# Two-layer transformer trunk: mixed attention, SwiGLU and gated embeddings, 512 tokens

A Trainium2 kernel in Tile, and a series of changes to it. Each change is traced through the code, then its result is given.

The kernel keeps 512 token rows of width 1024 in `x_rows` and runs two layers, each an attention mixer, a SwiGLU feed-forward and a gated embedding. Matrix products split operands into a rounded high part and a low remainder; `mm3` issues three matmuls per product. In `swiglu`, `up` forms one 128-row hidden block at a time. The generator `down` takes four blocks and multiplies them with `w2` as 2 x 2 blocks in seven products, some added straight into `x`, the others kept in `sums` until `flush`; the last six blocks are multiplied plainly. Tiles come from tagged slots, and semaphores derived from each tile's reads and writes order the engines and DMAs.

## The inputs

The reference program's inputs, by name, type and shape:

~~~text
x: float32 [1, 512, 1024]
p: float32 [2, 1, 512, 256]
a_w_in: float32 [1, 1024, 2080]
a_q_norm: float32 [1, 256]
a_w_uq: float32 [1, 256, 768]
a_kv_norm: float32 [1, 256]
a_w_ukv: float32 [1, 256, 1024]
a_w_out: float32 [1, 1024, 1024]
c_w_in: float32 [1, 1024, 3088]
c_b_f: float32 [1, 16]
c_w_out: float32 [1, 1024, 1024]
ffn_w1: float32 [2, 1024, 2816]
ffn_w3: float32 [2, 1024, 2816]
ffn_w2: float32 [2, 2816, 1024]
ln1_g: float32 [2, 1024]
ln1_b: float32 [2, 1024]
ln2_g: float32 [2, 1024]
ln2_b: float32 [2, 1024]
ple_w_proj: float32 [2, 256, 1024]
ple_w_gate: float32 [2, 1024, 1024]
ple_b_gate: float32 [2, 1024]
~~~

## The kernel

This version passes the check below. Parts that the changes do not touch are left out, as marked.

~~~python
from contextlib import ExitStack
import concourse.bass as bass
import concourse.tile as tile
from concourse import mybir
from concourse._compat import with_exitstack
from concourse.masks import make_identity
F32 = mybir.dt.float32
F32R = mybir.dt.float32r
AF = mybir.ActivationFunctionType
ALU = mybir.AluOpType
AX = mybir.AxisListType
P = 128
LINE = 32
S = 512
NT = S // P
D = 1024
KT = D // P
DEPTH = 2
ALPHA = (2.0 * DEPTH) ** 0.25
LN_EPS = 1e-5
RMS_EPS = 1e-6
LAT = 256
NOPE = 64
ROPE = 32
HR = ROPE // 2
MLA_H = 8
MLA_SCALE = float((NOPE + ROPE) ** -0.5)
SB_H = 8
FOX_H = 16
HD = 64
QK_SCALE = HD ** -0.5
DFF = 2816
NEG = -1.0e30
SOFT_CAP = 60.0
QOFF = [0, 128, 384, 768]
WIDE = 1536
AHEAD = 0
HALF = S // 2
GROUPS = 4
@with_exitstack
def trunk(ctx: ExitStack, tc: tile.TileContext, a, out):
    nc = tc.nc
    def pool(name, bufs, **kw):
        return ctx.enter_context(tc.tile_pool(name=name, bufs=bufs, **kw))
# ... lines 45 to 48 left out
    psum = pool("psum", 1, space=bass.MemoryType.PSUM)
    acts, dve, gps = nc.scalar, nc.vector, nc.gpsimd
    def temp(name, dtype=F32):
        return act.tile([P, S], dtype, tag="tmp", bufs=4, name=name)
    def wide(name, dtype=F32):
        return act.tile([P, WIDE], dtype, tag="pr", bufs=2, name=name)
    def spare(name, dtype=F32):
        return act.tile([P, D], dtype, tag="pl", bufs=4, name=name)
    def quad(name, dtype=F32R):
        return act.tile([P, 4, S], dtype, tag="qk", bufs=3, name=name)
    def row_tile(name, dtype=F32):
        return act.tile([P, D], dtype, tag="v", bufs=8, name=name)
    def small(n, name):
        return act.tile([P, n], F32, tag="small", bufs=12, name=name, padded_shape=[P, 16])
    def bank(tag, bufs):
        return lambda name: psum.tile([P, S], F32, tag=tag, bufs=bufs, name=name)
    ps_at, ps_o, ps_pq = bank("at", 4), bank("o", 2), bank("pq", 2)
    identr, mask_fox, mask_sb, neg_ones, neg_tri = (
        const.tile([P, P], F32R, name=n) for n in ("identr", "mask_fox", "mask_sb", "neg_ones", "neg_tri"))
    ident = identr.bitcast(F32)
    def make_constants():
        raw = [temp("scratch") for _ in range(2)]
        room = [t[:, n * P:(n + 1) * P] for t in raw for n in range(2)]
        make_identity(nc, room[0])
        nc.gpsimd.memset(room[1], 0.0)
# ... lines 74 to 76 left out
        nc.gpsimd.memset(room[3], -1.0)
        acts.copy(neg_ones, room[3])
        nc.gpsimd.affine_select(room[3], room[3], [[-1, P]], ALU.is_ge, 0.0, 0, 1)
        for o, v in ((identr, room[0]), (mask_sb, room[2]), (neg_tri, room[3]), (mask_fox, room[1])):
            acts.copy(o, v)
    columns = const.tile([P, LINE], F32, name="columns")
    minus_half = columns[:, 0:1]
    nc.gpsimd.memset(minus_half, -0.5)
    xTh = const.tile([P, KT, S], F32R, name="xTh")
    xTl = const.tile([P, KT, S], F32R, name="xTl")
    x_rows = const.tile([P, NT, D], F32, name="x")
    x = [x_rows[:, t, :] for t in range(NT)]
    def split(hi, lo, src, scale=1.0, eng=None):
        if isinstance(scale, float) and scale == 1.0:
            nc.scalar.copy(hi, src)
            (eng or nc.vector).tensor_tensor(lo, src, hi.bitcast(F32), ALU.subtract)
        else:
            nc.scalar.mul(hi, src, scale)
            nc.vector.scalar_tensor_tensor(lo, src, scale, hi.bitcast(F32), ALU.mult, ALU.subtract)
    DENSE = (acts,), (dve, dve, gps)
    STICK = (acts, dve), (gps,)
    MLA = (acts, dve), (gps,)
    FOX = (acts,), (gps,)
    engines, count = [DENSE], [0]
    def wload(src, n, m):
        hi = wpool.tile([P, D], F32R, tag="hi", name="whi")
        lo = wpool.tile([P, D], F32R, tag="lo", name="wlo")
        for c in range(0, n * m, S):
            end = min(c + S, n * m)
            raw = wpool.tile([P, S], F32, tag="raw", bufs=3, name="wraw")[:, 0:end - c]
            nc.sync.dma_start(raw, src[:, c:end])
            count[0] += 1
            eng_hi, eng_lo = (v[count[0] % len(v)] for v in engines[0])
            (eng_hi.copy if eng_hi is acts else eng_hi.tensor_copy)(hi[:, c:end], raw)
            eng_lo.tensor_tensor(lo[:, c:end], raw, hi[:, c:end].bitcast(F32), ALU.subtract)
        return [t[:, 0:n * m].rearrange("p (n m) -> p n m", n=n) for t in (hi, lo)]
    def mm3(o, lhs, rhs, first, last):
        nc.tensor.matmul(o, lhsT=lhs[0], rhs=rhs[1], start=first, stop=False)
        nc.tensor.matmul(o, lhsT=lhs[0], rhs=rhs[0], start=False, stop=False)
        nc.tensor.matmul(o, lhsT=lhs[1], rhs=rhs[0], start=False, stop=last)
    def both(t, f):
        return (f(t[0]), f(t[1]))
    def row_piece(w, k):
        return wload(w[k * P:(k + 1) * P, :], 1, D)
    xT = (xTh, xTl)
    def blk(t):
        return slice(t * P, (t + 1) * P)
    def x_block(k, t):
        return both(xT, lambda v: v[:, k, blk(t)])
    def x_all(k):
        return both(xT, lambda v: v[:, k, :])
    def transpose_x(t, ps_of):
        for half in range(2):
            pt = ps_of("ps_xt").rearrange("p (k q) -> p k q", k=4)
            for k in range(4):
                nc.tensor.transpose(pt[:, k, :], x[t][:, blk(half * 4 + k)], ident)
            ks = slice(half * 4, half * 4 + 4)
            split(xTh[:, ks, blk(t)], xTl[:, ks, blk(t)], pt)
    def broadcast(t, vec):
        nc.gpsimd.dma_start(t, vec.rearrange("(o n) -> o n", o=1).broadcast_to([P, D]))
        return t
    def power(o, base, e):
        nc.gpsimd.tensor_tensor(o, base, e, ALU.pow)
    def layer_norm(t, sums, g, b):
        room = quad("ln", F32).rearrange("p (c h) s -> p c (h s)", c=2)
        xg, dump = room[:, 0], room[:, 1]
        neg_mean, ss, ve, rstd = (small(1, n) for n in ("neg_mean", "ss", "ve", "rstd"))
        nc.vector.tensor_scalar(neg_mean, sums[0], sums[1], -1.0 / D, ALU.add, ALU.mult)
        nc.scalar.activation(dump, x[t], AF.Square, bias=neg_mean, accum_out=ss)
        nc.vector.scalar_tensor_tensor(xg, x[t], neg_mean, g, ALU.add, ALU.mult)
# ... lines 147 to 149 left out
        dve.scalar_tensor_tensor(x[t][:, :cut], xg[:, :cut], rstd, b[:, :cut], ALU.mult, ALU.add)
        acts.mul(x[t][:, cut:], xg[:, cut:], rstd)
        gps.tensor_tensor(x[t][:, cut:], x[t][:, cut:], b[:, cut:], ALU.add)
    def accumulate(t, half, ps, first, total=None):
        xs = x[t][:, half * S:(half + 1) * S]
        if first:
            nc.vector.scalar_tensor_tensor(xs, xs, ALPHA, ps, ALU.mult, ALU.add)
        elif total is not None:
            nc.vector.scalar_tensor_tensor(xs, xs, 1.0, ps, ALU.mult, ALU.add, accum_out=total)
        else:
            nc.vector.tensor_tensor(xs, xs, ps, ALU.add)
    def row_weights(w, rows):
        pieces = [row_piece(w, r) for r in rows]
        return lambda i, half: both(pieces[i], lambda v: v[:, 0, half * S:(half + 1) * S])
    def project_block(t, lhs, w, first, ps_of, sums=(None, None), halves=(0, 1)):
        n = len(lhs)
        for half in halves:
            ps = ps_of("ps_y")
            for i in range(n):
                mm3(ps, both(lhs[i], lambda v: v[:, blk(t)]), w(i, half), i == 0, i == n - 1)
            accumulate(t, half, ps, first, sums[half])
            yield 640 * n
    def store_values(ps):
        vt = row_tile("val", F32R)
        vv = vt.rearrange("p (h c d) -> p h c d", h=8, c=2)
        split(vv[:, :, 0], vv[:, :, 1], ps.rearrange("p (h d) -> p h d", h=8))
        return vt
    def store_part(vals, t, part, ps):
        if part % 2 == 0:
            vals[t, part // 2] = row_tile("val", F32R)
        vv = vals[t, part // 2].rearrange("p (h c d) -> p h c d", h=8, c=2)[:, 4 * (part % 2):4 * (part % 2) + 4]
        split(vv[:, :, 0], vv[:, :, 1], ps[:, 0:2 * P].rearrange("p (h d) -> p h d", h=4))
    def x_values(vals, part, src, ps_of, more=None):
        m = 2 * P + (more.shape[-1] if more is not None else 0)
        per = D // m
        pieces = [wload(src[:, k * m:min(k + per, KT) * m], min(per, KT - k), m) for k in range(0, KT, per)]
        yield 0
        for t in range(NT):
            ps = ps_of("ps_v")
            for k in range(KT):
                mm3(ps[:, 0:m], x_block(k, t), both(pieces[k // per], lambda v: v[:, k % per, :]), k == 0, k == KT - 1)
            if more is not None:
                nc.vector.tensor_copy(more[:, t, :], ps[:, 2 * P:m])
            store_part(vals, t, part, ps)
            yield 2560
    class Fill:
        def __init__(self):
            self.items, self.done, self.owed, self.primed = [], set(), 0.0, set()
        def add(self, name, gen, after=()):
            self.items.append((name, gen, set(after)))
        def step(self):
            ready = [n for n, (_, _, after) in enumerate(self.items) if after <= self.done]
            if not ready:
                return None
            for n in ready[:1 + AHEAD]:
                name, gen, after = self.items[n]
                if id(gen) not in self.primed:
                    self.primed.add(id(gen))
                    next(gen)
            name, gen, _ = self.items[ready[0]]
            cost = next(gen, None)
            if cost is None:
                self.done.add(name)
                del self.items[ready[0]]
                return 0
            return cost
        def run(self, ns):
            self.owed += ns
            while self.owed > 0:
                cost = self.step()
                if cost is None:
                    self.owed = 0
                    return
                self.owed -= cost
        def need(self, name):
            while name not in self.done:
                assert self.step() is not None, name
    def first_steps(gen, n):
        for _ in range(n):
            yield next(gen)
    def spread(emb):
        between, after = [2, 2, 2, 1], [0, 0, 0, 1]
        return [lambda t, n=n, end=end: [None for _ in zip(range(n[t]), emb)] if t < end else list(emb)
                for n, end in ((between, NT), (after, NT - 1))]
    low_keys = {}
    def project_qk(dst, hp, i, src, kind, twice, both_halves):
        piece = wload(src, KT, P)
        yield 0
        if i == 0:
            dst[hp] = quad("qkT")
        else:
            low_keys[kind, hp] = [act.tile([P, S], F32R, tag="pT", bufs=7, name="kl") for _ in range(1 + both_halves)]
        t = dst[hp]
        ps = ps_pq("ps_qkT")
        for k in range(KT):
            mm3(ps, both(piece, lambda v: v[:, k, :]), x_all(k), k == 0, k == KT - 1)
            if k % 2 == 1:
                yield 1280
        for j in range(2):
            own, other = slice(j * HD, (j + 1) * HD), slice((1 - j) * HD, (2 - j) * HD)
            hi, dup = t[own, 2 * i + j, :], t[other, 2 * i + j, :]
            if i == 0:
                acts.mul(hi, ps[own], QK_SCALE)
                dve.scalar_tensor_tensor(dup, ps[own], QK_SCALE, hi.bitcast(F32), ALU.mult, ALU.subtract)
            else:
                acts.copy(hi, ps[own])
                if twice[j] is gps:
                    gps.tensor_copy(dup, hi.bitcast(F32))
                else:
                    (acts.copy if twice[j] is acts else dve.tensor_copy)(dup, ps[own])
                low = low_keys[kind, hp][j if both_halves else 0]
                dve.tensor_tensor(low[own], ps[own], hi.bitcast(F32), ALU.subtract)
                if both_halves:
                    (acts.copy if j == 0 else gps.tensor_copy)(low[other], low[own].bitcast(F32))
    def qk_products(o, kind, hp, q, k, j, keys_first):
        (qt, qc, qs), (kt, kc, ks) = q, k
        low = low_keys[kind, hp]
        rows, low = (slice(0, P), low[j]) if len(low) == 2 else (slice(j * HD, (j + 1) * HD), low[0])
        passes = [(qt[rows, qc, qs], low[rows, ks]), (qt[:, qc, qs], kt[:, kc, ks])]
        for n, (qa, ka) in enumerate(passes):
            lhsT, rhs = (ka, qa) if keys_first else (qa, ka)
            nc.tensor.matmul(o, lhsT=lhsT, rhs=rhs, start=n == 0, stop=False)
    def project_out(w_out, fours, outs, first):
        lhs = [outs[2 * c + i] for c in fours for i in range(2)]
        for half in range(2):
            pieces = [wload(w_out[half, c], 2, S) for c in fours]
            if half == 0:
                yield 0
            for t in range(NT):
                yield from project_block(t, lhs, lambda i, half: both(pieces[i // 2], lambda v: v[:, i % 2, :]),
                                         first, ps_pq, halves=(half,))
    def project_out_last(w_out, fours, outs, norm, between=lambda t: None, after=lambda t: None):
        pieces = [[wload(w_out[half, c], 2, S) for c in fours] for half in range(2)]
        lhs = [outs[2 * c + i] for c in fours for i in range(2)]
        finish_rows(lhs, lambda i, half: both(pieces[half][i // 2], lambda v: v[:, i % 2, :]), False, norm, between, after)
    def finish_rows(lhs, w, first, norm, between=lambda t: None, after=lambda t: None):
        g, b = norm
        tags = [ps_at, ps_at, ps_at, ps_at, ps_pq, ps_pq, ps_at, ps_at]
        for t in range(NT):
            sums = small(1, "sum0"), small(1, "sum1")
            for _ in project_block(t, lhs, w, first, lambda name: tags.pop(0)(name), sums):
                pass
            layer_norm(t, sums, g, b)
        for t in range(NT):
            between(t)
            transpose_x(t, ps_o)
            after(t)
    def finish_head(both_heads, j, o_ps):
        low = temp("o_low")[0:HD, :]
        nc.scalar.copy(low, o_ps[HD:P, :])
        nc.vector.tensor_tensor(both_heads[j * HD:(j + 1) * HD, :], o_ps[0:HD, :], low, ALU.add)
    def split_pair(both_heads, room=None):
        if room is None:
            o = act.tile([P, 2, S], F32R, tag="g", bufs=3, name="oT")
        else:
            o = room[0][:, 2 * room[1]:2 * room[1] + 2, :]
        split(o[:, 0, :], o[:, 1, :], both_heads)
        return o[:, 0, :], o[:, 1, :]
    def parts_of(src, n, eng=None):
        th, tl = (act.tile([P, S], F32R, tag="pT", bufs=7, name=name)[:, :n] for name in ("pth", "ptl"))
        split(th, tl, src, eng=eng)
        return th, tl
    def add_values(o_ps, kb, pt, val, h, first, last):
        c = h * 2 * HD
        for n, t in enumerate(pt):
            nc.tensor.matmul(o_ps[:, kb * P:], lhsT=val[:, c:c + 2 * HD], rhs=t, start=first and n == 0,
                             stop=last and n == 1, skip_group_check=True)
    class Unit:
        pass
    def softmax_attention(n_pairs, head, mask, outs, fill, ns, kind, norm_engines, room):
        units = []
        for hp in range(n_pairs):
# ... lines 322 to 329 left out
        def values(u):
            h = u.h
            if u.i == 0:
                h.o_ps = ps_o("ps_o")
            add_values(h.o_ps, u.i, u.pt, h.vals(u.i), h.vh, u.i == 0, u.i == NT - 1)
        def transposes(u):
            u.ps = ps_at("ps_t")
            for qb in range(u.i, NT):
                nc.tensor.transpose(u.ps[:, blk(qb - u.i)], u.h.pr[:, QOFF[qb] + u.i * P:QOFF[qb] + (u.i + 1) * P], ident)
# ... lines 339 to 365 left out
        def normalise(u):
            h, qb = u.h, u.i
            pq = h.pr[:, QOFF[qb]:QOFF[qb] + u.n]
            rs = small(1, "rs")
            nc.vector.reciprocal(rs, h.sm[:, qb:qb + 1])
            if norm_engines[qb] is acts:
                acts.mul(pq, pq, rs)
            else:
                norm_engines[qb].tensor_scalar(pq, pq, rs, None, ALU.mult)
        def finish(h):
            if h.j == 0:
                pair_out[h.hp] = temp("o")
            finish_head(pair_out[h.hp], h.j, h.o_ps)
            if h.j == 1:
                outs[h.hp] = split_pair(pair_out.pop(h.hp), room.get(h.hp))
                fill.done.add(("out" + "_" + kind, h.hp))
        def at(i):
            return units[i] if 0 <= i < len(units) else None
# ... lines 384 to 401 left out
    def stick_attention(n_pairs, pair, vals, outs, fill, ns, kind, room):
# ... lines 403 to 412 left out
        def scores(u):
            if u.kb == NT - 1 and u.j == 0:
                pair_out["qk", u.hp] = pair(u.hp)
            qk = pair_out["qk", u.hp]
            u.z = ps_at("ps_z")
            qk_products(u.z[:, :u.n], "b", u.hp, (qk, u.j, slice(u.kb * P, S)), (qk, 2 + u.j, blk(u.kb)), u.j, True)
            nc.tensor.matmul(u.z[:, 0:P], lhsT=identr, rhs=mask_sb, start=False, stop=True)
            if u.kb == 0 and u.j == 1:
                fill.done.add(("scores" + "_" + kind, u.hp))
        def later(u):
            mms = [(neg_ones, v, u.n - n) for n, parts in u.h.later for v in parts]
            mms += [(neg_tri, u.sh, 0), (neg_tri, u.sl, 0)]
            u.h.later.append((u.n, (u.sh, u.sl)))
            for i, (w, rhs, c) in enumerate(mms):
                nc.tensor.matmul(u.z[:, c:u.n], lhsT=w, rhs=rhs, start=False, stop=i == len(mms) - 1,
                                 skip_group_check=True)
        def values(u):
            h = u.h
            if u.kb == NT - 1:
                h.o_ps = ps_o("ps_o")
                nc.vector.memset(h.o_ps, 0.0)
            add_values(h.o_ps, u.kb, u.pt, vals[u.kb, 0], 2 * u.hp + u.j, False, u.kb == 0)
        def finish(u):
            if u.j == 0:
                pair_out[u.hp] = temp("o")
            finish_head(pair_out[u.hp], u.j, u.h.o_ps)
            if u.j == 1:
                outs[u.hp] = split_pair(pair_out.pop(u.hp), room.get(u.hp))
                fill.done.add(("out" + "_" + kind, u.hp))
        def at(i):
            return units[i] if 0 <= i < len(units) else None
        for i in range(-1, len(units) + 3):
            A, B, C = at(i + 1), at(i), at(i - 2)
# ... lines 446 to 462 left out
            if A:
# ... lines 464 to 469 left out
                else:
                    A.sh, A.sl = (act.tile([P, S], F32R, tag="pT", bufs=7, name=n) for n in ("sph", "spl"))
            if A:
                split(A.sh, A.sl, A.s, eng=dve if A.kb < 2 else gps)
            if C and C.kb == 0:
                finish(C)
            fill.run(ns(i))
            yield
    def embedding(i, e):
        ph, pl = [spare(n, F32R) for n in ("pTh", "pTl")]
        pT = [(ph[:, k * S:(k + 1) * S], pl[:, k * S:(k + 1) * S]) for k in range(2)]
        w = [row_piece(a["ple_w_proj"][i], k) for k in range(2)]
        yield 0
        for half in range(2):
            pin = temp("pin")
            nc.sync.dma_start(pin, a["pT"][i, half * P:(half + 1) * P, :])
            split(pT[half][0], pT[half][1], pin)
            yield 0
        for t in range(NT):
            et = row_tile("emb")
            e.append(et)
            for half in range(2):
                ps = ps_pq("ps_e")
                for k in range(2):
                    mm3(ps, both(pT[k], lambda v: v[:, blk(t)]),
                        both(w[k], lambda v: v[:, 0, half * S:(half + 1) * S]), k == 0, k == 1)
                nc.scalar.copy(et[:, half * S:(half + 1) * S], ps)
                yield 1280
    def gate(i, e, w, done):
        bg = broadcast(spare("bgate"), a["ple_b_gate"][i])
        pieces = [wload(w[0, c], 2, S) for c in range(4)]
        def block(t, half, cuts=1):
            ps = ps_at("ps_g")
            n = S // cuts
            for c in range(cuts):
                cs = slice(c * n, (c + 1) * n)
                hs = slice(half * S + c * n, half * S + (c + 1) * n)
                for k in range(KT):
                    mm3(ps[:, cs], x_block(k, t), both(pieces[k // 2], lambda v: v[:, k % 2, cs]), k == 0, k == KT - 1)
                s = temp("sg")[:, cs]
                nc.vector.tensor_tensor(s, ps[:, cs], bg[:, hs], ALU.add)
                nc.scalar.activation(s, s, AF.Sigmoid)
                nc.vector.tensor_tensor(s, s, e[t][:, hs], ALU.mult)
                nc.vector.tensor_tensor(x[t][:, hs], x[t][:, hs], s, ALU.add)
                if i == DEPTH - 1:
                    nc.sync.dma_start(out[0, blk(t), hs], x[t][:, hs])
            done(t, half)
        def rest():
            pieces[:] = [wload(w[1, c], 2, S) for c in range(4)]
            for t in range(NT):
                block(t, 1, 2 if i == DEPTH - 1 and t == NT - 1 else 1)
        return lambda t: block(t, 0), rest
    def swiglu(i, finish):
        w1, w3, w2 = a["ffn_w1"][i], a["ffn_w3"][i], a["ffn_w2"][i]
        nf = DFF // P
        def up(f, g, cuts=1):
            pieces = [wload(w[f], KT, P) for w in (w1, w3)]
            hps = [ps_at("ps_h") for _ in pieces]
            n = S // cuts
            for c in range(cuts):
                cs = slice(c * n, (c + 1) * n)
                for piece, ps in zip(pieces, hps):
                    for k in range(KT):
                        mm3(ps[:, cs], both(piece, lambda v: v[:, k, :]), both(xT, lambda v: v[:, k, cs]),
                            k == 0, k == KT - 1)
            s = temp("silu")
            nc.scalar.activation(s, hps[0], AF.Silu)
            g(s, hps[1])
        def as_parts(g):
            def put(s, h):
                nc.vector.tensor_tensor(s, s, h, ALU.mult)
                split(g[0], g[1], s)
            return put
        def as_block(halves, p, k):
            def put(s, h):
                for n, half in enumerate(halves):
                    fs = slice(n * HALF, (n + 1) * HALF)
                    nc.vector.tensor_tensor(half[:, p, k, :], s[:, fs], h[:, fs], ALU.mult)
            return put
        sums = {}
        def down(f0, halves):
            first = f0 == 0
            raw = []
            for p in range(2):
                t = quad("w2raw", F32)
                nc.sync.dma_start(t.rearrange("p (k j) c -> p k (j c)", k=2),
                                  w2[(f0 + 2 * p) * P:(f0 + 2 * p + 2) * P, :].rearrange("(k p) c -> p k c", k=2))
                raw.append(t)
            B = [[halves[i][:, :, k, :] for i in range(2)] for k in range(2)]
            def W(j, k):
                return [t[:, 2 * k + j, :] for t in raw]
            s3, s1 = ([wide(n)[:, q * S:(q + 1) * S] for q in range(2)] for n in ("s3", "s1"))
            n1, n2, n3, n4 = (temp(n).rearrange("p (q s) -> p q s", q=2) for n in ("n1", "n2", "n3", "n4"))
            def add(o, a, b, eng):
                for q in range(2):
                    eng[q].tensor_tensor(o[q], a[q], b[q], ALU.add)
            def operands(m):
                tt = dve.tensor_tensor
                ws, bs = [(W(0, 1), B[1][0]), (W(0, 0), B[0][0]), (s3, n3), (s1, n1), (s1, n2), (W(1, 1), n4),
                          (s1, B[1][1])][m]
                if m == 2:
                    add(s3, W(0, 0), W(1, 0), (dve, gps))
                    tt(n3, B[0][1], B[1][1], ALU.subtract)
                elif m == 3:
                    add(s1, W(1, 0), W(1, 1), (dve, gps))
                    tt(n1, B[0][0], B[0][1], ALU.subtract)
                elif m == 4:
                    add(s1, s1, W(0, 0), (dve, gps))
                    dve.scalar_tensor_tensor(n2, B[1][1], -1.0, n1, ALU.mult, ALU.subtract)
                elif m == 5:
                    tt(n4, n2, B[1][0], ALU.add)
                elif m == 6:
                    add(s1, s1, W(0, 1), (dve, gps))
                parts = act.tile([P, 2, S], F32R, tag="g", bufs=3, name="bparts")
                bh, bl = (parts[:, c, :].rearrange("p (q s) -> p q s", q=2) for c in range(2))
                acts.copy(bh, bs)
                dve.tensor_tensor(bl, bs, bh.bitcast(F32), ALU.subtract)
                hi = wpool.tile([P, D], F32R, tag="hi", name="whi")
                lo = wpool.tile([P, D], F32R, tag="lo", name="wlo")
                wh, wl = ([v[:, q * S:(q + 1) * S] for q in range(2)] for v in (hi, lo))
                for q in range(2):
                    acts.copy(wh[q], ws[q])
                    (dve, gps)[(q + m) % 2].tensor_tensor(wl[q], ws[q], wh[q].bitcast(F32), ALU.subtract)
                return (bh, bl), (wh, wl)
            ready = operands(0)
            for m in range(7):
                (bs, ws), ready = ready, operands(m + 1) if m < 6 else None
                for tb in range(2):
                    ps = (ps_pq, ps_o)[tb]("ps_m")
                    for q in range(2):
                        mm3(ps, both(bs, lambda v: v[:, q, blk(tb)]), both(ws, lambda v: v[q]), q == 0, q == 1)
                    if m in (0, 5, 6):
                        o = x[tb + 2 * (m == 6)][:, (m == 5) * S:(m == 5) * S + S]
                        if first:
                            dve.scalar_tensor_tensor(o, o, ALPHA, ps, ALU.mult, ALU.add)
                        else:
                            dve.tensor_tensor(o, o, ps, ALU.add)
                    else:
                        if first and tb == 0:
                            sums[m] = row_tile("acc").rearrange("p (t c) -> p t c", t=2)
                        o = sums[m][:, tb, :]
                        if first:
                            acts.copy(o, ps)
                        else:
                            dve.tensor_tensor(o, o, ps, ALU.add)
                yield
        def flush():
            q1, q7, p5, p6 = (sums[m] for m in (1, 2, 3, 4))
            h00, h01, h10, h11 = (x_rows[:, 2 * i:2 * i + 2, j * S:(j + 1) * S] for j in range(2) for i in range(2))
            dve.tensor_tensor(p6, q1, p6, ALU.add)
            gps.tensor_tensor(h00, h00, q1, ALU.add)
            dve.tensor_tensor(h10, h10, q7, ALU.add)
            dve.tensor_tensor(q7, q7, p5, ALU.subtract)
            gps.tensor_tensor(h01, h01, p5, ALU.add)
            dve.scalar_tensor_tensor(h11, h11, ALPHA, q7, ALU.mult, ALU.add)
            dve.tensor_tensor(h10, h10, p6, ALU.subtract)
            gps.tensor_tensor(h01, h01, p6, ALU.add)
            dve.tensor_tensor(h11, h11, p6, ALU.subtract)
        def down_pair(f0, gs):
            w = row_weights(w2, [f0 + j for j in range(len(gs))])
            for t in range(NT):
                for _ in project_block(t, gs, w, False, ps_pq):
                    pass
        steps = iter(())
        def after_up(n):
            for _ in zip(range(n), steps):
                pass
        plain = nf - 4 * GROUPS
        for f0 in range(0, 4 * GROUPS, 4):
            halves = [spare("gb").rearrange("p (q k s) -> p q k s", q=2, k=2) for _ in range(2)]
            for n in range(4):
                up(f0 + n, as_block(halves, n // 2, n % 2), 2 if f0 + n == 0 else 1)
                after_up(2)
            after_up(7)
            steps = down(f0, halves)
        waiting = None
        for f in range(nf - plain, nf, 2):
            group = quad("gT")
            gs = [(group[:, 2 * j, :], group[:, 2 * j + 1, :]) for j in range(2)]
            for j in range(2):
                up(f + j, as_parts(gs[j]))
                if f == nf - plain:
                    after_up(3)
            if waiting is None:
                after_up(7)
                flush()
            else:
                down_pair(*waiting)
            waiting = (f, gs)
        finish(gs, row_weights(w2, [nf - 2, nf - 1]))
    def mixer_mla_sb(norm, e):
        w_out = a["a_w_out"]
        fill = Fill()
        outs_a, outs_b = {}, {}
        lat_room = []
        qr_dram = dram.tile([2, P, S], F32, name="qr_dram")
        kr_dram = dram.tile([ROPE, S], F32, name="kr_dram")
        latT = []
        tt = nc.vector.tensor_tensor
        def latent(c):
            width = LAT if c == 0 else LAT + ROPE
            per = 4 if c == 0 else 3
            src = a["w_lat"][c]
            pieces, at = [], []
            for k0 in range(0, KT, per):
                n = min(per, KT - k0)
                pieces.append(wload(src[:, k0 * width:(k0 + n) * width], n, width))
                at += [(len(pieces) - 1, j) for j in range(n)]
            yield 0
            hi, lo = spare("lath", F32R), spare("latl", F32R)
            latT.append([(hi[:, f * S:(f + 1) * S], lo[:, f * S:(f + 1) * S]) for f in range(2)])
            if c == 0:
                lat_room.append(row_tile("kr"))
                nc.gpsimd.dma_start(lat_room[0][:, S:], a["lat_g"].rearrange("(o n) -> o n", o=1).broadcast_to([P, S]))
            gain = lat_room[0][:, S + c * LAT:S + (c + 1) * LAT]
            if c == 1:
                kr_all = lat_room[0][:, 0:S].rearrange("p (c t r) -> p c t r", c=4, t=NT)
                kr, krr, kt = kr_all[:, 0], kr_all[:, 1], kr_all[:, 2]
                rot_n = kr_all[:, 3].rearrange("p t (c r) -> p c t r", c=2)
                nc.gpsimd.dma_start(kr_all[:, 3], a["rot_n"])
# ... lines 690 to 705 left out
            def transposes(t, cn):
                ps = ps_o("ps_lt")
                for f in range(2):
                    nc.tensor.transpose(ps[:, blk(f)], cn[:, blk(f)], ident)
                o = [v.rearrange("p (f s) -> p f s", f=2)[:, :, blk(t)] for v in (hi, lo)]
                split(*o, ps[:, 0:2 * P].rearrange("p (f s) -> p f s", f=2))
            cns = []
# ... lines 713 to 757 left out
        def mla_values():
            wv = wload(a["up_v"], 2, S)
            yield 0
            for t in range(NT):
                ps = ps_pq("ps_va")
                for k in range(2):
                    mm3(ps, both(latT[1][k], lambda v: v[:, blk(t)]), both(wv, lambda v: v[:, k, :]), k == 0, k == 1)
                va.append(store_values(ps))
                yield 1280
# ... lines 767 to 784 left out
        def mla_head(hp, j):
            fill.need(("qa", hp))
            fill.need("va")
            qk = qk_a[hp]
            def scores(qb, ps):
                nc.tensor.matmul(ps[:, :(qb + 1) * P], lhsT=qk[0:100, j, blk(qb)], rhs=qk[0:100, 2 + j, 0:(qb + 1) * P],
                                 start=True, stop=True)
            return scores, None, lambda kb: va[kb], 2 * hp + j
        def sb_qk(hp):
            fill.need(("qb", hp, 1))
            if hp >= 2:
                fill.need("vb")
            return qk_b[hp]
# ... lines 798 to 812 left out
        def add_qb(hp, after=()):
            for i in range(2):
                fill.add(("qb", hp, i), project_qk(qk_b, hp, i, w_qk[i, hp], "b", (dve, dve), False), after)
# ... lines 816 to 849 left out
    def mixer_fox(norm, e):
# ... lines 851 to 854 left out
        fn = const.tile([P, NT, FOX_H], F32, name="fn")
# ... lines 856 to 871 left out
        nd_dram = dram.tile([FOX_H // 2, D], F32, name="nd_dram")
# ... lines 873 to 892 left out
        biases = {}
        engines[0] = FOX
        def key_bias(hp):
            if hp not in biases and hp < FOX_H // 2:
                biases[hp] = spare("kbias")
                nc.gpsimd.dma_start(biases[hp], nd_dram[hp:hp + 1, :].broadcast_to([P, D]))
            return biases.get(hp)
        def fox_head(hp, j):
            fill.need(("q", hp, 1))
            if hp >= 2:
                fill.need(("v", hp // 2))
            kb = key_bias(hp)[:, j * S:(j + 1) * S]
            key_bias(hp + 1)
            t = qk[hp]
            def scores(qb, ps):
                n = (qb + 1) * P
                qk_products(ps[:, :n], "f", hp, (t, j, blk(qb)), (t, 2 + j, slice(0, n)), j, False)
            h = 2 * hp + j
            return scores, lambda qb: (kb, dn[:, qb, h:h + 1]), lambda kb: vf[kb, h // 8], h % 8
        for _ in softmax_attention(8, fox_head, mask_fox, outs, fill, lambda s: 1800, "f",
                                   [gps, gps, dve, dve], {5: (xTh, 0), 6: (xTh, 1), 7: (xTh, 2)}):
            pass
        while fill.step() is not None:
            pass
        engines[0] = DENSE
        project_out_last(w_out, [3], outs, norm(), *spread(emb))
    nc.scalar.preload_act_table_set("natural_log_exp_and_others")
    for i in range(DEPTH):
        def norm_params(gname, bname):
            return [broadcast(spare(n), a[n][i]) for n in (gname, bname)]
        e = []
        mixer = mixer_mla_sb if i % 2 == 0 else mixer_fox
        mixer(lambda: norm_params("ln1_g", "ln1_b"), e)
        def done(t, half):
            if i < DEPTH - 1 and half == 1 and t > 0:
                transpose_x(t - 1, ps_o)
                if t == NT - 1:
                    transpose_x(t, ps_o)
        def finish(gs, w):
            first_half, rest = gate(i, e, a["w_gate"][i], done)
            finish_rows(gs, w, False, norm_params("ln2_g", "ln2_b"), after=first_half)
            rest()
        swiglu(i, finish)
class Both:
    def __init__(self, first, second):
        self.first, self.second = first, second
    def __getitem__(self, k):
        return self.first[k] if k < 4 else self.second[k - 4]
_INS = ["x", "p", "a_w_in", "a_q_norm", "a_w_uq", "a_kv_norm", "a_w_ukv", "a_w_out", "c_w_in", "c_b_f", "c_w_out",
        "ffn_w1", "ffn_w3", "ffn_w2", "ln1_g", "ln1_b", "ln2_g", "ln2_b", "ple_w_proj", "ple_w_gate", "ple_b_gate"]
def _rotary_tables(np):
    f = np.float32
    inv = f(1.0) / (f(10000.0) ** (np.arange(0, ROPE, 2, dtype=f) / f(ROPE)))
    ang = np.arange(S, dtype=f)[:, None] * inv[None, :].astype(f)
    cs = np.stack([np.cos(ang), np.sin(ang)]).astype(f)
    rot_t = np.ascontiguousarray(np.tile(cs.transpose(2, 0, 1), (MLA_H, 1, 1)))
    rot_n = np.ascontiguousarray(cs.reshape(2, NT, P, HR).transpose(2, 1, 0, 3).reshape(P, NT, ROPE))
    return {"rot_t": rot_t, "rot_n": rot_n}
def _chunk_rows(np):
    rows = np.zeros((NT, 4, NT, 2, 64), np.float32)
    for t in range(NT):
        rows[t, 0:2, t, 0] = NEG
        rows[t, 2:4, t, 1] = 1.0
    return {"chunk_rows": rows.reshape(NT, 4, S)}
def _laid_out(np, given):
    def columns(w, m):
        k, n = w.shape[0] // P, w.shape[1] // m
        return w.reshape(k, P, n, m).transpose(2, 1, 0, 3).reshape(n, P, k * m)
    def row_pairs(w):
        return w.reshape(4, 2, P, S).transpose(0, 2, 1, 3).reshape(4, P, 2 * S)
    def halves(w):
        return np.stack([row_pairs(w[:, h * S:(h + 1) * S]) for h in range(2)])
    out = {}
# ... lines 966 to 972 left out
    out["w_vf"] = columns(w[:, 2 * D:3 * D], 2 * P)
    first = np.concatenate([w[:, 2 * D:2 * D + 2 * P], w[:, 3 * D:]], axis=1)
    out["w_vf0"] = columns(first, 2 * P + FOX_H)[0]
    for n in ("a_w_out", "c_w_out"):
        out[n] = halves(given.pop(n)[0])
    out["w_gate"] = np.stack([halves(v) for v in given.pop("ple_w_gate")])
    for n in ("ffn_w1", "ffn_w3"):
        out[n] = np.stack([columns(v, P) for v in given.pop(n)])
# ... lines 981 to 989 left out
def kernel(**inputs):
# ... lines 991 to 1001 left out
    for n, v in given.items():
        arrays[f"in_{n}_dram"] = v
        aps[n] = nc.dram_tensor(f"in_{n}_dram", v.shape, mybir.dt.from_np(v.dtype), kind="ExternalInput").ap()
    aps["w_lat"] = [aps["w_lat0"], aps["w_lat1"]]
    shape = given["x"].shape
    o = nc.dram_tensor("out_0_dram", shape, F32, kind="ExternalOutput").ap()
# ... lines 1008 to 1012 left out
~~~

## The check

Each version is built for the chip and then run in the instruction-level simulator with its race detector on. The run must end, and the outputs must be finite and agree with the reference within bounds. A version can fail by a data race (a PSUM bank conflict among them), a semaphore race, a deadlock, NaN or inf, wrong values, a read of memory that it has not written, or a refusal by the build. The simulator fills memory that was never written with NaN and refuses most reads of bytes that still belong to an earlier tile. Tile gives a tile its slot at its first write; tiles of one tag take their slots in the order in which the code first writes them, while other ready work may be reordered; a deadlock over slots is found when the kernel is built.

## Change 1, to the kernel above

~~~diff
--- before.py
+++ after.py
@@ -598,7 +598,7 @@
                     ps = (ps_pq, ps_o)[tb]("ps_m")
                     for q in range(2):
                         mm3(ps, both(bs, lambda v: v[:, q, blk(tb)]), both(ws, lambda v: v[q]), q == 0, q == 1)
-                    if m in (0, 5, 6):
+                    if m in (1, 5, 6):
                         o = x[tb + 2 * (m == 6)][:, (m == 5) * S:(m == 5) * S + S]
                         if first:
                             dve.scalar_tensor_tensor(o, o, ALPHA, ps, ALU.mult, ALU.add)
@@ -614,7 +614,7 @@
                             dve.tensor_tensor(o, o, ps, ALU.add)
                 yield
         def flush():
-            q1, q7, p5, p6 = (sums[m] for m in (1, 2, 3, 4))
+            q1, q7, p5, p6 = (sums[m] for m in (0, 2, 3, 4))
             h00, h01, h10, h11 = (x_rows[:, 2 * i:2 * i + 2, j * S:(j + 1) * S] for j in range(2) for i in range(2))
             dve.tensor_tensor(p6, q1, p6, ALU.add)
             gps.tensor_tensor(h00, h00, q1, ALU.add)
~~~

The change accumulates the product of step `m == 1`, instead of `m == 0`, straight into `x`, and has `flush` take `q1` from `sums[0]`. Two things are to be checked: whether `operands(0)` and `operands(1)` form the products that `q1` and the direct addition into `x` stand for, and whether `sums[0]` is created at the first group and accumulated over every later group before `flush` reads it.

`operands` lists `(W(0, 1), B[1][0])` at index 0 and `(W(0, 0), B[0][0])` at index 1. With Xjk for `W(j, k)` and Yki for `B[k][i]`, step 0 forms X01·Y10 and step 1 forms X00·Y00. For m = 1 the direct target is `x[tb][:, 0:S]`, which is `h00`. So `h00` gets X00·Y00 directly and X01·Y10 as `q1`, and is complete.

`q1` also enters `p6` and through it the other three quadrants. Before `q1` is added, `h01` collects (X00+X01+X10+X11)·Y11, then `p5` = (X10+X11)·(Y00−Y01) and `p6` = (X00+X10+X11)·(Y01−Y00−Y11). These sum to X01·Y11 + X00·Y01 − X00·Y00. Only X00·Y00 cancels the last term, but `q1` is now X01·Y10. `h01` is left with X01·Y10 − X00·Y00 too much, and `h10` and `h11` with the opposite.

`sums[0]` itself is created at `f0` = 0 with `tb` = 0, filled for both `tb`, and added to in the three later groups; `after_up(7)` drains the last before `flush`. The buffer is complete but holds the wrong product for three quadrants.

Verdict: it gives wrong values.

Result: the version gave wrong values.

~~~text
output 0 (1, 512, 1024): relative error 1.847e-01 (under 2e-2 is asked for); farthest at (0, 378, 302): -0.8811796307563782 for -2.0810904502868652
~~~

## Change 2, to the kernel above

~~~diff
--- before.py
+++ after.py
@@ -97,6 +97,7 @@
     STICK = (acts, dve), (gps,)
     MLA = (acts, dve), (gps,)
     FOX = (acts,), (gps,)
+    SWIGLU = (acts,), (dve, nc.sync)
     engines, count = [DENSE], [0]
     def wload(src, n, m):
         hi = wpool.tile([P, D], F32R, tag="hi", name="whi")
@@ -108,7 +109,11 @@
             count[0] += 1
             eng_hi, eng_lo = (v[count[0] % len(v)] for v in engines[0])
             (eng_hi.copy if eng_hi is acts else eng_hi.tensor_copy)(hi[:, c:end], raw)
-            eng_lo.tensor_tensor(lo[:, c:end], raw, hi[:, c:end].bitcast(F32), ALU.subtract)
+            if eng_lo is nc.sync:
+                nc.scalar.mul(lo[:, c:end], raw, -1.0)
+                gps.dma_start(lo[:, c:end], src[:, c:end], accum_op=ALU.add)
+            else:
+                eng_lo.tensor_tensor(lo[:, c:end], raw, hi[:, c:end].bitcast(F32), ALU.subtract)
         return [t[:, 0:n * m].rearrange("p (n m) -> p n m", n=n) for t in (hi, lo)]
     def mm3(o, lhs, rhs, first, last):
         nc.tensor.matmul(o, lhsT=lhs[0], rhs=rhs[1], start=first, stop=False)
@@ -521,6 +526,7 @@
         return lambda t: block(t, 0), rest
     def swiglu(i, finish):
         w1, w3, w2 = a["ffn_w1"][i], a["ffn_w3"][i], a["ffn_w2"][i]
+        engines[0] = SWIGLU
         nf = DFF // P
         def up(f, g, cuts=1):
             pieces = [wload(w[f], KT, P) for w in (w1, w3)]
@@ -549,37 +555,37 @@
         sums = {}
         def down(f0, halves):
             first = f0 == 0
+            blocks = w2[f0 * P:(f0 + 4) * P, :].rearrange("(k q p) (j c) -> p q k j c", q=2, k=2, j=2)
             raw = []
             for p in range(2):
                 t = quad("w2raw", F32)
-                nc.sync.dma_start(t.rearrange("p (k j) c -> p k (j c)", k=2),
-                                  w2[(f0 + 2 * p) * P:(f0 + 2 * p + 2) * P, :].rearrange("(k p) c -> p k c", k=2))
+                nc.sync.dma_start(t[:, 0, :], blocks[:, p, 0, 0, :])
+                nc.sync.dma_start(t[:, 2:4, :], blocks[:, p, 1])
                 raw.append(t)
             B = [[halves[i][:, :, k, :] for i in range(2)] for k in range(2)]
             def W(j, k):
                 return [t[:, 2 * k + j, :] for t in raw]
-            s3, s1 = ([wide(n)[:, q * S:(q + 1) * S] for q in range(2)] for n in ("s3", "s1"))
+            wsum = [wide(n)[:, 0:D].rearrange("p (q c) -> p q c", q=2) for n in ("s3", "s1")]
+            s3, s1 = ([t[:, q, :] for q in range(2)] for t in wsum)
+            def add(t, k, j, first=False):
+                gps.dma_start(t, blocks[:, :, k, j, :], accum_op=ALU.bypass if first else ALU.add)
+            add(wsum[0], 0, 0, True)
+            add(wsum[0], 0, 1)
+            add(wsum[1], 0, 1, True)
+            add(wsum[1], 1, 1)
             n1, n2, n3, n4 = (temp(n).rearrange("p (q s) -> p q s", q=2) for n in ("n1", "n2", "n3", "n4"))
-            def add(o, a, b, eng):
-                for q in range(2):
-                    eng[q].tensor_tensor(o[q], a[q], b[q], ALU.add)
             def operands(m):
                 tt = dve.tensor_tensor
-                ws, bs = [(W(0, 1), B[1][0]), (W(0, 0), B[0][0]), (s3, n3), (s1, n1), (s1, n2), (W(1, 1), n4),
+                ws, bs = [(W(0, 0), B[0][0]), (W(0, 1), B[1][0]), (s3, n3), (s1, n1), (s1, n2), (W(1, 1), n4),
                           (s1, B[1][1])][m]
                 if m == 2:
-                    add(s3, W(0, 0), W(1, 0), (dve, gps))
                     tt(n3, B[0][1], B[1][1], ALU.subtract)
                 elif m == 3:
-                    add(s1, W(1, 0), W(1, 1), (dve, gps))
                     tt(n1, B[0][0], B[0][1], ALU.subtract)
                 elif m == 4:
-                    add(s1, s1, W(0, 0), (dve, gps))
                     dve.scalar_tensor_tensor(n2, B[1][1], -1.0, n1, ALU.mult, ALU.subtract)
                 elif m == 5:
                     tt(n4, n2, B[1][0], ALU.add)
-                elif m == 6:
-                    add(s1, s1, W(0, 1), (dve, gps))
                 parts = act.tile([P, 2, S], F32R, tag="g", bufs=3, name="bparts")
                 bh, bl = (parts[:, c, :].rearrange("p (q s) -> p q s", q=2) for c in range(2))
                 acts.copy(bh, bs)
@@ -589,16 +595,21 @@
                 wh, wl = ([v[:, q * S:(q + 1) * S] for q in range(2)] for v in (hi, lo))
                 for q in range(2):
                     acts.copy(wh[q], ws[q])
-                    (dve, gps)[(q + m) % 2].tensor_tensor(wl[q], ws[q], wh[q].bitcast(F32), ALU.subtract)
+                    dve.tensor_tensor(wl[q], ws[q], wh[q].bitcast(F32), ALU.subtract)
+                if m == 3:
+                    add(wsum[1], 0, 0)
+                elif m == 4:
+                    add(wsum[1], 1, 0)
                 return (bh, bl), (wh, wl)
             ready = operands(0)
+            yield
             for m in range(7):
                 (bs, ws), ready = ready, operands(m + 1) if m < 6 else None
                 for tb in range(2):
                     ps = (ps_pq, ps_o)[tb]("ps_m")
                     for q in range(2):
                         mm3(ps, both(bs, lambda v: v[:, q, blk(tb)]), both(ws, lambda v: v[q]), q == 0, q == 1)
-                    if m in (0, 5, 6):
+                    if m in (1, 5, 6):
                         o = x[tb + 2 * (m == 6)][:, (m == 5) * S:(m == 5) * S + S]
                         if first:
                             dve.scalar_tensor_tensor(o, o, ALPHA, ps, ALU.mult, ALU.add)
@@ -614,7 +625,7 @@
                             dve.tensor_tensor(o, o, ps, ALU.add)
                 yield
         def flush():
-            q1, q7, p5, p6 = (sums[m] for m in (1, 2, 3, 4))
+            q1, q7, p5, p6 = (sums[m] for m in (0, 2, 3, 4))
             h00, h01, h10, h11 = (x_rows[:, 2 * i:2 * i + 2, j * S:(j + 1) * S] for j in range(2) for i in range(2))
             dve.tensor_tensor(p6, q1, p6, ALU.add)
             gps.tensor_tensor(h00, h00, q1, ALU.add)
@@ -638,7 +649,7 @@
         for f0 in range(0, 4 * GROUPS, 4):
             halves = [spare("gb").rearrange("p (q k s) -> p q k s", q=2, k=2) for _ in range(2)]
             for n in range(4):
-                up(f0 + n, as_block(halves, n // 2, n % 2), 2 if f0 + n == 0 else 1)
+                up(f0 + n, as_block(halves, n % 2, n // 2), 2 if f0 + n == 0 else 1)
                 after_up(2)
             after_up(7)
             steps = down(f0, halves)
~~~

The change forms some low weight parts in `wload` and the sums `s3` and `s1` by accumulating DMAs, reorders the first two products, and regroups the row blocks of `w2`. Two things are to be checked: whether `as_block`, `W` and `blocks` give each (q, k) the same row block in all seven products, and whether `lo` ends as `raw` minus `hi` after the negated write and the accumulation.

`as_block(halves, n % 2, n // 2)` puts hidden block 2k + q of the group at place (q, k). `blocks` splits rows as `"(k q p) (j c) -> p q k j c"`, so its row block is also 2k + q. `raw[p]` gets index 0 from `blocks[:, p, 0, 0, :]` and 2 and 3 from `blocks[:, p, 1]`; `W` reads only those. `s3` sums both j at k = 0. `s1` starts as (k, j) = (0, 1) + (1, 1), gains (0, 0) once step 3 has split it and (1, 0) once step 4 has, as steps 4 and 6 require. Step 0 is now `W(0, 0)` with `B[0][0]`, which `flush` takes as `q1`. All seven products pair equal blocks.

When `eng_lo` is `nc.sync`, `hi` is an `acts.copy` of `raw`. `nc.scalar.mul(lo[:, c:end], raw, -1.0)` rounds the exact negation into the same type on the same engine, so `lo` = −`hi`. The DMA then adds the `src` bytes that `raw` was loaded from, leaving `raw` − `hi`. It touches `lo`, so it waits for the multiply. It issues from `gps`, where the Trainium skill ("DMA: Bandwidth & Descriptors") places accumulation and casting.

Verdict: it passes the check.

Result: the version passed the check.

## Change 3, on top of change 2

~~~diff
--- before.py
+++ after.py
@@ -653,20 +653,25 @@
                 after_up(2)
             after_up(7)
             steps = down(f0, halves)
-        waiting = None
-        for f in range(nf - plain, nf, 2):
-            group = quad("gT")
-            gs = [(group[:, 2 * j, :], group[:, 2 * j + 1, :]) for j in range(2)]
-            for j in range(2):
-                up(f + j, as_parts(gs[j]))
-                if f == nf - plain:
-                    after_up(3)
-            if waiting is None:
+            next(steps)
+        waiting = []
+        for f in range(nf - plain, nf):
+            if len(waiting) < 2:
+                g = spare("gT", F32R).rearrange("p (c s) -> p c s", c=2)
+            elif f % 2 == 0:
+                group = quad("gT")
+            if len(waiting) >= 2:
+                g = group[:, 2 * (f % 2):2 * (f % 2) + 2]
+            up(f, as_parts((g[:, 0, :], g[:, 1, :])))
+            waiting.append((g[:, 0, :], g[:, 1, :]))
+            after_up(2)
+            if f == nf - plain + 3:
                 after_up(7)
                 flush()
-            else:
-                down_pair(*waiting)
-            waiting = (f, gs)
+            if f >= nf - 2:
+                n = 2 * (f - nf + 2)
+                down_pair(nf - plain + n, waiting[n:n + 2])
+        gs = waiting[-2:]
         finish(gs, row_weights(w2, [nf - 2, nf - 1]))
     def mixer_mla_sb(norm, e):
         w_out = a["a_w_out"]
@@ -941,6 +946,7 @@
                     transpose_x(t, ps_o)
         def finish(gs, w):
             first_half, rest = gate(i, e, a["w_gate"][i], done)
+            engines[0] = DENSE
             finish_rows(gs, w, False, norm_params("ln2_g", "ln2_b"), after=first_half)
             rest()
         swiglu(i, finish)
~~~

The change starts each `down` with `next(steps)`, runs the last six blocks singly with `gT` from `spare` then `quad`, moves the first `down_pair` call to f = 20, and resets `engines[0]` in `finish`. Two things are to be checked: whether the `gT` tiles find free "pl" and "qk" slots beside `halves` and `w2raw`, and whether each `waiting` entry meets its own rows of `w2` exactly once.

Tag "pl" has 4 slots, and each group's `halves` take two. The `down` of the group at `f0` = 8 is drained by the `after_up` calls before the `down` at 12 is made, so its two slots are free for the `gT` tiles of f = 16 and 17. Tag "qk" has 3 slots. `next(steps)` fills two with the last `w2raw` pair, and the `gT` of f = 18 takes the third. `down` has 8 yields: one call at `next(steps)`, then two after each `up`. `operands(5)`, the last reader of `w2raw`, is issued at call 6, after f = 18, so f = 20 finds a free slot. No release waits on a later tile.

`waiting` receives f = 16 to 21 in order. At f = 20, n = 0 pairs entries 16 and 17 with rows from `nf - plain` = 16. At f = 21, n = 2 pairs 18 and 19 with rows from 18. `gs = waiting[-2:]` meets rows 20 and 21 in `finish`. Each block is used once. The last product is issued at call 8, at f = 19, where `flush` follows and scales `h11` by `ALPHA`; both `down_pair` calls add after that.

Verdict: it passes the check.

Result: the version passed the check.

## Change 4, to the kernel above

~~~diff
--- before.py
+++ after.py
@@ -642,20 +642,25 @@
                 after_up(2)
             after_up(7)
             steps = down(f0, halves)
-        waiting = None
-        for f in range(nf - plain, nf, 2):
-            group = quad("gT")
-            gs = [(group[:, 2 * j, :], group[:, 2 * j + 1, :]) for j in range(2)]
-            for j in range(2):
-                up(f + j, as_parts(gs[j]))
-                if f == nf - plain:
-                    after_up(3)
-            if waiting is None:
+            next(steps)
+        waiting = []
+        for f in range(nf - plain, nf):
+            if len(waiting) < 2:
+                g = spare("gT", F32R).rearrange("p (c s) -> p c s", c=2)
+            elif f % 2 == 0:
+                group = quad("gT")
+            if len(waiting) >= 2:
+                g = group[:, 2 * (f % 2):2 * (f % 2) + 2]
+            up(f, as_parts((g[:, 0, :], g[:, 1, :])))
+            waiting.append((g[:, 0, :], g[:, 1, :]))
+            after_up(2)
+            if f == nf - plain + 3:
                 after_up(7)
                 flush()
-            else:
-                down_pair(*waiting)
-            waiting = (f, gs)
+            if f >= nf - 2:
+                n = 2 * (f - nf + 2)
+                down_pair(nf - plain + n, waiting[n:n + 2])
+        gs = waiting[-2:]
         finish(gs, row_weights(w2, [nf - 2, nf - 1]))
     def mixer_mla_sb(norm, e):
         w_out = a["a_w_out"]
@@ -930,6 +935,7 @@
                     transpose_x(t, ps_o)
         def finish(gs, w):
             first_half, rest = gate(i, e, a["w_gate"][i], done)
+            engines[0] = DENSE
             finish_rows(gs, w, False, norm_params("ln2_g", "ln2_b"), after=first_half)
             rest()
         swiglu(i, finish)
~~~

The change advances each new `down` once with `next(steps)`, computes the last six blocks singly with `gT` from `spare` then `quad`, defers the first `down_pair` call to f = 20, and sets `engines[0]` in `finish`. Two things are to be checked: whether all seven products of the last `down` are issued before `flush` reads `sums`, and whether the "pl" and "qk" slots the `gT` tiles need are released without a circular wait.

`down` yields seven times, once after each product; its first call issues `operands(0)`, `operands(1)` and product 0. `next(steps)` makes that call on a fresh generator. Two calls after each of f = 16, 17 and 18 bring the total to 1 + 6 = 7, so product 6 is issued at f = 18. `flush` comes at f = 19, after a further `after_up(7)`. An earlier group has room for 1 + 8 calls before its `after_up(7)`. Every entry of `sums` is therefore complete.

Tag "pl" has 4 slots. Group 8's `down` was drained before group 12's was made, so its two `halves` slots serve the `gT` tiles of f = 16 and 17, which `down_pair` reads at f = 20. Tag "qk" has 3 slots: the last `w2raw` pair and the `gT` of f = 18 fill them. `operands(6)` reads `W(0, 1)` last, at call 6 after f = 18, so the pair is released before f = 20 asks. Each wait is for a reader issued earlier, so no circle closes.

The slices pair entries 16–17, 18–19 and 20–21 with those same rows of `w2`. Setting `engines[0]` to `DENSE` only picks engines.

Verdict: it passes the check.

Result: the version passed the check.

## Change 5, on top of change 3

~~~diff
--- before.py
+++ after.py
@@ -559,8 +559,8 @@
             raw = []
             for p in range(2):
                 t = quad("w2raw", F32)
-                nc.sync.dma_start(t[:, 0, :], blocks[:, p, 0, 0, :])
-                nc.sync.dma_start(t[:, 2:4, :], blocks[:, p, 1])
+                nc.sync.dma_start(t.rearrange("p (k j) c -> p k (j c)", k=2),
+                                  w2[(f0 + 2 * p) * P:(f0 + 2 * p + 2) * P, :].rearrange("(k p) c -> p k c", k=2))
                 raw.append(t)
             B = [[halves[i][:, :, k, :] for i in range(2)] for k in range(2)]
             def W(j, k):
~~~

The change loads each `w2raw` tile with one DMA of two consecutive row blocks of `w2`, in place of two DMAs from slices of `blocks`. Two things are to be checked: whether `W(j, k)[q]` holds the row block that `halves` and the `blocks` sums use for the same q and k, and whether the DMA fills every part of `w2raw` that `W` reads.

The new load splits rows (f0 + 2p)·P onward as `"(k p) c -> p k c"`, so `raw[q]` holds at index 2k + j the row block 2q + k of the group. `as_block(halves, n % 2, n // 2)` stores hidden block 2k + q at place (q, k), and `blocks`, split as `"(k q p) (j c)"`, also counts 2k + q. The two numberings agree at (0, 0) and (1, 1). At (q, k) = (1, 0) `W` holds row block 2 where `halves` has hidden block 1; at (0, 1) it holds row block 1 against hidden block 2.

Step 0 uses `W(0, 0)`, so its q = 1 term multiplies hidden block 1 by row block 2. Steps 1 and 5 use `W(0, 1)` and `W(1, 1)`, whose q = 0 terms are crossed the other way. Steps 2, 3, 4 and 6 use sums from `blocks`, which stay right, so the seven products no longer cancel. Step 5 goes directly into `h10`, and `q1` from step 0 reaches all four quadrants in `flush`.

The one DMA does fill all of `w2raw`: two row blocks of 1024 columns cover indices 0 to 3, and `W` reads 0, 2 and 3. The numbers are finite, and `x` is wrong.

Verdict: it gives wrong values.

Result: the version gave wrong values.

~~~text
output 0 (1, 512, 1024): relative error 2.255e-01 (under 2e-2 is asked for); farthest at (0, 137, 969): 0.6875040531158447 for 2.4229092597961426
~~~

## Change 6, to the kernel above

~~~diff
--- before.py
+++ after.py
@@ -638,7 +638,7 @@
         for f0 in range(0, 4 * GROUPS, 4):
             halves = [spare("gb").rearrange("p (q k s) -> p q k s", q=2, k=2) for _ in range(2)]
             for n in range(4):
-                up(f0 + n, as_block(halves, n // 2, n % 2), 2 if f0 + n == 0 else 1)
+                up(f0 + n, as_block(halves, n % 2, n // 2), 2 if f0 + n == 0 else 1)
                 after_up(2)
             after_up(7)
             steps = down(f0, halves)
~~~

The change swaps the two indices passed to `as_block`, so block `n` of a group is stored in `halves` at `p = n % 2` and `k = n // 2`. Two things are to be checked: whether all four (p, k) places of both `halves` tiles are written before `down` reads them, and whether each place holds the block whose rows of `w2` lie at the matching place in `raw`.

`n` runs over 0 to 3 and now gives (p, k) = (0, 0), (1, 0), (0, 1) and (1, 1). For each, `put` in `as_block` loops over both `halves` tiles and writes `half[:, p, k, :]`. All four `up` calls come before `steps = down(f0, halves)`, so every place is written before `down` reads it.

Place (q, k) therefore holds hidden block `f0` + q + 2k. `raw[p]` is loaded from rows (f0 + 2p)·P onward, split as `"(k p) c -> p k c"`, and `W(j, k)` takes index 2k + j of each, so its q-th entry is row block `f0` + 2q + k. The two agree at (0, 0) and (1, 1). At (1, 0) the hidden side has block 1 and the weight side block 2; at (0, 1) the hidden side has block 2 and the weight side block 1.

Each `mm3` in `down` contracts the same q on both sides, and the seven products together form the sum over q and k of these pairs. So hidden block 1 meets rows 2 of `w2` and hidden block 2 meets rows 1, in all four groups of each layer. Every quadrant of `x` receives finite but wrong sums.

Verdict: it gives wrong values.

Result: the version gave wrong values.

~~~text
output 0 (1, 512, 1024): relative error 2.146e-01 (under 2e-2 is asked for); farthest at (0, 369, 339): 0.10040272772312164 for 1.5291407108306885
~~~
